# A change to a kernel

A Trainium2 kernel in raw Bass. Each change is traced through the code before it is run; then its result is given, and at the end why.

## The inputs

From the reference program:

~~~python
D_MODEL = 1024
BATCH = 1
SEQ = 256
DEPTH = 2
HEAD_DIM = 64
N_HEADS_A = 4
N_HEADS_B = 6
N_HEADS_C = 6
WIDTH_A = N_HEADS_A * HEAD_DIM
WIDTH_B = N_HEADS_B * HEAD_DIM
WIDTH_C = N_HEADS_C * HEAD_DIM
MIX_WIDTH = WIDTH_A + WIDTH_B + WIDTH_C
DIFF_DIM = HEAD_DIM // 2
ROPE_THETA = 500000.0
ROPE_FRACTION = 4
Q_BLOCK = 128
DILATED_CONFIGS = ((128, 1), (512, 4), (2048, 16))
SW_BLOCK = 64
GRID_W = 64
NA_ROWS_MAX = 8
NA_COLS = 16
D_FF_DENSE = 2816
N_EXPERTS = 8
TOP_K = 2
D_FF_EXPERT = 3584
N_DENSE = (DEPTH + 1) // 2
N_MOE = DEPTH // 2
DEEPNORM_ALPHA = (2 * DEPTH) ** 0.25
DEEPNORM_BETA = (8 * DEPTH) ** -0.25
LN_EPS = 1e-5
NEG = -1e30
kernel_name = 'hybrid_diff_dilated_natten_moe_encoder'
_drawn_inputs = setup_inputs
def setup_inputs(seed: int = 0) -> dict:
    key = jax.random.key(seed)
    ks = jax.random.split(key, 18)
    D = D_MODEL
    f32 = jnp.float32
    def nrm(k, shape, scale):
        return jax.random.normal(k, shape, f32) * scale
    col_scale = np.ones(3 * MIX_WIDTH, np.float32)
    off = 0
    for w in (WIDTH_A, WIDTH_B, WIDTH_C):
        col_scale[off + 2 * w: off + 3 * w] = DEEPNORM_BETA
        off += 3 * w
    return {
        'x': nrm(ks[0], (BATCH, SEQ, D), 1.0),
        'w_in': nrm(ks[1], (DEPTH, D, 3 * MIX_WIDTH), D ** -0.5) * jnp.asarray(col_scale),
        'w_out': nrm(ks[2], (DEPTH, MIX_WIDTH, D), MIX_WIDTH ** -0.5 * DEEPNORM_BETA),
        'beta_mix': 1.0 + nrm(ks[3], (DEPTH, MIX_WIDTH), 0.02),
        'diff_lambda': nrm(ks[4], (DEPTH, 4, DIFF_DIM), 0.1),
        'diff_norm_g': 1.0 + nrm(ks[5], (DEPTH, HEAD_DIM), 0.02),
        'na_rpb': nrm(ks[6], (DEPTH, N_HEADS_C, 2 * NA_ROWS_MAX - 1, 2 * NA_COLS - 1), 0.02),
        'ln1_g': 1.0 + nrm(ks[7], (DEPTH, D), 0.02),
        'ln1_b': nrm(ks[8], (DEPTH, D), 0.02),
        'ln2_g': 1.0 + nrm(ks[9], (DEPTH, D), 0.02),
        'ln2_b': nrm(ks[10], (DEPTH, D), 0.02),
        'ffn_w_gate': nrm(ks[11], (N_DENSE, D, D_FF_DENSE), D ** -0.5),
        'ffn_w_up': nrm(ks[12], (N_DENSE, D, D_FF_DENSE), D ** -0.5),
        'ffn_w_down': nrm(ks[13], (N_DENSE, D_FF_DENSE, D), D_FF_DENSE ** -0.5 * DEEPNORM_BETA),
        'moe_w_router': nrm(ks[14], (N_MOE, D, N_EXPERTS), D ** -0.5),
        'moe_w_gate': nrm(ks[15], (N_MOE, N_EXPERTS, D, D_FF_EXPERT), D ** -0.5),
        'moe_w_up': nrm(ks[16], (N_MOE, N_EXPERTS, D, D_FF_EXPERT), D ** -0.5),
        'moe_w_down': nrm(ks[17], (N_MOE, N_EXPERTS, D_FF_EXPERT, D), D_FF_EXPERT ** -0.5 * DEEPNORM_BETA),
    }
def setup_inputs(seed=0):
    import zlib
    import numpy as np
    out = dict(_drawn_inputs(seed))
    spreads = {}
    factors = {'beta_mix': 7.239, 'diff_lambda': 3.895, 'diff_norm_g': 8.0, 'na_rpb': 64.0}
    for name, (base, spread) in spreads.items():
        noise = np.random.default_rng([zlib.crc32(name.encode()), seed]).standard_normal(out[name].shape)
        drawn = base * np.exp(spread * noise) if base else spread * noise
        out[name] = __import__('jax').numpy.asarray(drawn.astype(out[name].dtype))
    for name, factor in factors.items():
        out[name] = (out[name] * factor).astype(out[name].dtype)
    return out
~~~

## The kernel

This version passes the check below. Parts that the changes do not touch are left out, as marked.

~~~python
from contextlib import ExitStack
import math
import numpy as np
import concourse.bass as bass
from concourse import mybir
P = 128
D = 1024
SEQ = 256
NT = SEQ // P
KT = D // P
DEPTH = 2
HD = 64
HA, HB, HC = 4, 6, 6
WA, WB, WC = HA * HD, HB * HD, HC * HD
# ... lines 15 to 18 left out
F_DENSE, F_EXP, NE = 2816, 3584, 8
# ... lines 20 to 23 left out
SMALL = P // 4
MAX_LARGE = min(NE, TOP * SEQ // (SMALL + 1))
CW = 512
# ... lines 27 to 43 left out
U_IN = 2 * IN_CHUNKS
U_OUT = D // 256
FFN_W = [CW] * (F_DENSE // CW) + [F_DENSE % CW]
U_FFN_COL = [2] * (F_DENSE // CW) + [1]
U_FFN = 2 * sum(U_FFN_COL) + F_DENSE // 256
BASE_IN = [0, U_IN + U_OUT + U_FFN]
BASE_OUT = [b + U_IN for b in BASE_IN]
# ... lines 51 to 91 left out
assert TOP * SEQ > NE * SMALL, "one expert at least is large, so that the first is"
# ... lines 93 to 109 left out
for _name, _w in (("ident", P), ("iota", P), ("before", P), ("ones", P), ("lower", NE * NE),
# ... lines 111 to 115 left out
def shape_table():
# ... lines 117 to 121 left out
    put("ident", np.eye(P))
# ... lines 123 to 147 left out
def encoder(nc, x, w_in, w_out, beta_mix, diff_lambda, diff_norm_g, na_rpb, ln1_g, ln1_b, ln2_g, ln2_b,
            ffn_w_gate, ffn_w_up, ffn_w_down, moe_w_router, moe_w_gate, moe_w_up, moe_w_down, table, out):
    ctx = ExitStack()
    with ctx:
# ... lines 152 to 159 left out
        xT_hi = sb("xT_hi", [P, KT, SEQ], F32R)
        xT_lo = sb("xT_lo", [P, KT, SEQ], F32R)
# ... lines 162 to 166 left out
        router_parts = sb("router_parts", [P, KT, 2 * NE], F32R)
# ... lines 168 to 176 left out
        with ExitStack() as s:
            proj = sb("proj", [P, NT, QKV], scope=s)
            qk_hi = sb("qk_hi", [P, 2 * KT, SEQ], F32R, scope=s)
            qk_lo = sb("qk_lo", [P, 2 * KT, SEQ], F32R, scope=s)
# ... lines 181 to 189 left out
            router = sb("router", [P, KT, NE], scope=s)
# ... lines 191 to 201 left out
        with ExitStack() as s:
            hT_hi = sb("hT_hi", [P, F_EXP // P, SEQ], F32R, scope=s)
            hT_lo = sb("hT_lo", [P, F_EXP // P, SEQ], F32R, scope=s)
            xs = sb("xs", [P, KT, SMALL], scope=s)
# ... lines 206 to 233 left out
        bank = ctx.enter_context(nc.psum_tensor("bank", [P, 8, CW], F32))
        rpb_dram = nc.dram_tensor("rpb_scratch", [DEPTH, 2, HC, 6, P], F32)
# ... lines 236 to 241 left out
        ident = const("ident")
# ... lines 243 to 247 left out
        hi_done = sem("hi_done")
# ... lines 249 to 252 left out
        t_hi = sem("t_hi")
        t_lo = sem("t_lo")
# ... lines 255 to 357 left out
            GROUPS += [(seg, kind, qt, pair) for pair in pairs]
        NG = len(GROUPS)
        SEG_END = [max(i for i, g in enumerate(GROUPS) if g[0] == seg) + 1 for seg in range(len(SEGMENTS))]
        NSEG = len(SEGMENTS)
        SUM_AT = {"a": 0, "b": 8, "c": 14}
        def prob_matrices(kind):
            return 1 if kind == "a" else 2
        def sum_column(kind, heads, i):
            return SUM_AT[kind] + (2 * heads[0] + i if kind == "a" else heads[i])
        SLOT_AT = {(4, 1): 0, (5, 0): 1, (5, 1): 2, (6, 0): 3, (6, 1): 4, (7, 0): 5, (7, 1): 6, (8, 0): 7,
                   (9, 0): 8, (9, 1): 9, (10, 0): 10, (10, 1): 11, (11, 0): 12, (11, 1): 13}
        SCORES_AT = {(3, 1): 0, (4, 0): 1, (4, 1): 2, (5, 0): 3, (5, 1): 4, (6, 0): 5, (6, 1): 6, (7, 0): 7,
                     (8, 0): 8, (8, 1): 9, (9, 0): 10, (9, 1): 11, (10, 0): 12, (10, 1): 13, (11, 0): 14, (11, 1): 15}
        EXPS_AT = {((2 * u + tt + 1) // 2, (tt + 1) % 2): a for (u, tt), a in SCORES_AT.items()}
        VALUES_AT = {(5, 0): 0, (5, 1): 1, (6, 0): 2, (6, 1): 3, (7, 0): 4, (7, 1): 5, (8, 0): 6, (8, 1): 7,
                     (9, 1): 8, (10, 0): 9, (10, 1): 10, (11, 0): 11, (11, 1): 12}
        QK_BEFORE = {(2, 1): (0, 1), (9, 1): (5,), (10, 0): (6,)}
        QK_BEHIND = {(7, 1): (2, 3), (8, 0): (4,), (11, 1): (7,)}
        QK_BANK = [2, 3, 0, 1, 2, 6, 7, 6]
# ... lines 377 to 382 stand in the diff
            if k < 2:
                return [(j, k) for j in range(4)]
            base, r = (4, k - 2) if k < 5 else (10, k - 5)
            if r < 2:
                return [(base + 3 * a + b, r) for a in range(2) for b in range(2)]
            return [(base + 3 * a + 2, tt) for a in range(2) for tt in range(NT)]
        def qk_part(t, k):
            if k < 2:
                return t[:, 0:4, k * P:(k + 1) * P]
            base, r = (4, k - 2) if k < 5 else (10, k - 5)
            v = t[:, base:base + 6, :].rearrange("p (a b) t -> p a b t", b=3)
            return v[:, :, 0:2, r * P:(r + 1) * P] if r < 2 else v[:, :, 2, :]
        def qk_psum_part(k):
            v = bank[:, QK_BANK[k], :]
            if k < 2:
                return v.rearrange("p (k t) -> p k t", t=P)
            if k in (4, 7):
                return v.rearrange("p (a t) -> p a t", a=2)
# ... lines 401 to 415 left out
        def _(sp):
            def load_tokens(tt):
                sp.dma_start(xtok[:, tt, :], x[0, tt * P:(tt + 1) * P, :]).then_inc(x_in[tt], 16)
            def load(n, src, free=None, first=True):
# ... lines 420 to 423 left out
                k = src.shape[1]
                to = raw[:, n % NR, :].rearrange("p (k n) -> p k n", k=k)
                if n in (BASE_IN[0], BASE_MOE) and first:
                    sp.dma_start(to[:, 0:k // 2, :], src[:, 0:k // 2, :]).then_inc(first_in, 16)
                    sp.dma_start(to[:, k // 2:, :], src[:, k // 2:, :]).then_inc(raw_in[n % NR], 16)
                else:
                    sp.dma_start(to, src).then_inc(raw_in[n % NR], 16)
# ... lines 431 to 436 left out
            for l in range(DEPTH):
                for u in range(U_IN):
# ... lines 439 to 442 left out
                    load(BASE_IN[l] + u, columns(w_in[l], u // 2, u % 2, 2, CW))
# ... lines 444 to 452 left out
            def expert_block(n, e, kind, c, part, free=None, first=False):
                if kind == "down":
                    src = moe_w_down[0, bass.ds(e, 1), c * 256:(c + 1) * 256, :]
                else:
                    w = moe_w_gate if kind == "gate" else moe_w_up
                    k = D // 2
                    src = w[0, bass.ds(e, 1), part * k:(part + 1) * k, c * CW:(c + 1) * CW]
                load(n, src.rearrange("o (k p) n -> p (o k) n", p=P), free, first)
            def expert_loads(units, order, e_large, e_small, off, off_l, again=None):
# ... lines 462 to 472 left out
                for j, u in enumerate(order):
                    who, i, kind, c, part = units[u]
                    if (who, i) not in experts:
                        at = sp.snap(e_large + i if who == "L" else e_small + i)
                        experts[who, i] = sp.value_load(work[0:1, bass.ds(at, 1)], min_val=0, max_val=NE - 1)
                        if j == 0:
                            first_at = at
# ... lines 480 to 517 left out
        def _(pool):
# ... lines 519 to 537 left out
            def toeplitz(l):
                pool.wait_ge(scratch_in, 32 * (l + 1))
                for rl in range(2):
                    src = bass.AP(tensor=rpb_dram, offset=(l * 2 + rl) * HC * 6 * P,
                                  ap=[[1, GRID_W], [P, HC * 6], [1, GRID_W]])
                    pool.dma_start(shifted[rl * GRID_W:(rl + 1) * GRID_W], src).then_inc(toeplitz_in, 16)
# ... lines 544 to 560 left out
            for l in range(DEPTH):
# ... lines 562 to 568 left out
                if l == 0:
                    pool.wait_ge(unit_used, BASE_IN[0] + 6)
                pool.dma_start(row[:], beta_mix[l:l + 1, :].broadcast_to([P, D])).then_inc(beta_in, 16)
                if l == 0:
                    pool.wait_ge(unit_used, BASE_IN[0] + 9)
# ... lines 574 to 583 left out
        @block.scalar
        def _(act):
            act.dma_start(tab[:, 0:P], table[:, 0:P]).then_inc(ident_in, 16)
            def split_hi(n):
                act.wait_ge(raw_in[n % NR], 16 * (n // NR + 1))
                if n >= NH:
                    act.wait_ge(unit_used, n - NH + 1)
                nc.scalar.activation(w_hi[:, n % NH, :], raw[:, n % NR, :], ACT.Copy).then_inc(hi_done, 1)
            HALVES = (slice(0, UNIT // 2), slice(UNIT // 2, UNIT))
            def first_split_hi(n, times):
                act.wait_ge(first_in, 16 * times)
                nc.scalar.activation(w_hi[:, n % NH, HALVES[0]], raw[:, n % NR, HALVES[0]], ACT.Copy).then_inc(first_hi, 1)
                act.wait_ge(raw_in[n % NR], 16 * (n // NR + 1))
                nc.scalar.activation(w_hi[:, n % NH, HALVES[1]], raw[:, n % NR, HALVES[1]], ACT.Copy).then_inc(hi_done, 1)
            def static_split(n):
                if n < BASE_MOE:
                    split_hi(n)
            def transposed(rnd, tt):
                for half in range(2):
# ... lines 603 to 609 stand in the diff
            def merged_group(l, m):
                act.wait_ge(m_psum, N_MERGED * l + m + 1)
                nc.scalar.activation(merged_part(qk_hi, m), merged_psum_part(m), ACT.Copy).then_inc(m_hi, 1)
            def proj_copy(l, u, tt):
                j = u // 2
                if tt == 0:
                    act.wait_ge(proj_psum, l * IN_CHUNKS + j + 1)
                else:
                    act.wait_ge(unit_used, BASE_IN[l] + u + 1)
                nc.scalar.activation(proj[:, tt, j * CW:(j + 1) * CW], bank[:, 6 + tt, :],
                                     ACT.Copy).then_inc(proj_in, 1)
            def exps(l, a):
                seg, kind, qt, heads = GROUPS[a]
                ga = l * NG + a
                act.wait_ge(max_done, ga + 1)
                if ga >= 2:
                    act.wait_ge(p_psum, ga - 1)
                for i in range(2):
                    at = sum_column(kind, heads, i)
                    src = bank[:, 2 * (ga % 2) + i, 0:SEQ] if kind == "a" else score[:, ga % 2, i, :]
                    ins = nc.scalar.activation(prob[:, ga % 2, i, :], src, ACT.Exp,
                                               bias=neg_max[:, ga % 4, i:i + 1],
                                               scale=DIFF ** -0.5 if kind == "a" else 1.0,
                                               accum_out=sums[:, qt, at:at + 1])
                ins.then_inc(exp_done, 1)
            def prob_copy(l, a):
# ... lines 636 to 640 left out
                nc.scalar.activation(probT[:, ga % 2, 0:n, :], bank[:, 4, 0:n * P].rearrange("p (n q) -> p n q", q=P),
                                     ACT.Copy).then_inc(p_in, 1)
# ... lines 643 to 646 left out
            def hidden_hi(c, w, cb, tts, off_c=0):
                act.wait_ge(h_psum, cb + c + 1 + off_c)
                for tt in tts:
                    n = w[c] // P
                    b = 4 + tt if len(tts) > 1 else 4 + c % 2
                    ins = nc.scalar.activation(hT_hi[:, 4 * c:4 * c + n, tt * P:(tt + 1) * P],
                                               bank[:, b, 0:w[c]].rearrange("p (k t) -> p k t", t=P), ACT.Copy)
# ... lines 654 to 672 left out
            for l in range(DEPTH):
# ... lines 674 to 680 left out
                for u in range(U_IN):
                    for tt in range(NT):
# ... lines 683 to 697 left out
                        if (u, tt) == (1, 1):
                            static_split(BASE_IN[l] + NH)
                        if 0 < u < U_IN - 1 and tt == 1:
                            static_split(BASE_IN[l] + u + NH)
# ... lines 702 to 732 left out
            def large_split(at, load, o, off, use):
                n, m = BASE_MOE + load[at[o]], BASE_MOE + o
                if o == 0 and at is LARGE_AT["trio"]:
# ... lines 736 to 741 left out
                if o >= NH:
                    act.wait_ge(unit_used, BASE_MOE + at[o - NH] + 1 + off)
                elif at is LARGE_AT["trio"]:
# ... lines 745 to 747 left out
                nc.scalar.activation(w_hi[:, m % NH, :], raw[:, n % NR, :], ACT.Copy).then_inc(hi_done, 1)
            def gathered(item):
                act.wait_ge(gather_psum, item + 1)
                nc.scalar.activation(xs[:], bank[:, 5, 0:KT * SMALL].rearrange("p (k j) -> p k j", j=SMALL),
                                     ACT.Copy).then_inc(g_in, 1)
            def small_half(c, kind, cs, used):
# ... lines 754 to 758 left out
                nc.scalar.activation(hid_s[P // 2:P, c % 2, :], bank[P // 2:P, 6 if kind == "gate" else 7, :],
                                     ACT.Copy).then_inc(s_half, 1)
# ... lines 761 to 763 left out
            def small_hidden(c, cs):
                act.wait_ge(s_psum, cs + (c + 1))
                nc.scalar.activation(hs[:, 4 * c:4 * c + 4, :],
                                     bank[:, 5, 0:4 * SMALL].rearrange("p (k j) -> p k j", j=SMALL),
                                     ACT.Copy).then_inc(s_in, 1)
# ... lines 769 to 774 left out
            def large_hidden_hi(c, tt, eb):
                act.wait_ge(e_psum, eb + (2 * c + tt + 1))
                nc.scalar.activation(hT_hi[:, 4 * c:4 * c + 4, tt * P:(tt + 1) * P],
                                     bank[:, 4, :].rearrange("p (k t) -> p k t", t=P), ACT.Copy).then_inc(e_hi, 1)
            def small_outputs(units, used):
                act.wait_ge(unit_used, used)
                nc.scalar.activation(yo[:], bank[:, small_out(units), :], ACT.Copy).then_inc(y_in, 1)
            def run_units(units, at, load, off, use, large, small):
                fix = act.snap if units is not TRIO else int
                for o in range(min(AHEAD, len(at))):
                    large_split(at, load, o, off, use)
# ... lines 786 to 788 left out
                for u, (who, i, kind, c, part) in enumerate(units):
# ... lines 790 to 804 left out
                    if u in at[0:-AHEAD]:
                        large_split(at, load, at.index(u) + AHEAD, off, use)
# ... lines 807 to 830 left out
        def _(dve):
# ... lines 832 to 834 left out
                ins.then_inc(dve_step, 1)
                dve.wait_ge(dve_step, steps[0])
            def split_lo(n, off=0):
                dve.wait_ge(hi_done, n + 1 + off)
                nc.vector.tensor_tensor(w_lo[:, n % NH, :], raw[:, n % NR, :], w_hi[:, n % NH, :].bitcast(F32),
                                        ALU.subtract).then_inc(lo_done, 1)
            HALVES = (slice(0, UNIT // 2), slice(UNIT // 2, UNIT))
            def first_split_lo(n, times):
                for half, (ready, count) in enumerate(((first_hi, times), (hi_done, n + 1))):
                    dve.wait_ge(ready, count)
                    h = HALVES[half]
                    ins = nc.vector.tensor_tensor(w_lo[:, n % NH, h], raw[:, n % NR, h], w_hi[:, n % NH, h].bitcast(F32),
                                                  ALU.subtract)
                ins.then_inc(lo_done, 1)
            def static_split(n):
                if n < BASE_MOE:
                    split_lo(n)
            def transposed(rnd, tt):
                for half in range(2):
# ... lines 854 to 860 stand in the diff
                nc.vector.tensor_tensor(qk_part(qk_lo, k), qk_psum_part(k), qk_part(qk_hi, k).bitcast(F32),
                                        ALU.subtract).then_inc(qk_lo_in, 1)
            def merged_group(l, m):
                dve.wait_ge(m_hi, N_MERGED * l + m + 1)
                nc.vector.tensor_tensor(merged_part(qk_lo, m), merged_psum_part(m), merged_part(qk_hi, m).bitcast(F32),
                                        ALU.subtract).then_inc(m_lo, 1)
            def masked_bias(l):
                dve.wait_ge(toeplitz_in, 32 * (l + 1))
                mask = const("mask_c").unsqueeze(1).broadcast_to([P, HC * 6, GRID_W])
                nc.vector.tensor_tensor(bias_c[:].rearrange("p h j c -> p (h j) c"), shifted[:, :, ::-1], mask,
                                        ALU.add).then_inc(bias_ready, 1)
            def rotary(c0, width, half, groups, name, rc, rs, chunk_count):
                dve.wait_ge(proj_in, chunk_count)
                cos = const("cos_" + name, NT, 2 * half).unsqueeze(2).broadcast_to([P, NT, groups, 2 * half])
                sin = const("sin_" + name, NT, half).unsqueeze(2).broadcast_to([P, NT, groups, half])
                v = proj[:, :, c0:c0 + groups * width].rearrange("p t (g w) -> p t g w", w=width)
                nc.vector.tensor_tensor(rc, v[:, :, :, 0:2 * half], cos, ALU.mult)
                nc.vector.tensor_tensor(rs[:, :, :, 0:half], v[:, :, :, half:2 * half], sin, ALU.mult)
                link(nc.vector.tensor_tensor(rs[:, :, :, half:2 * half], v[:, :, :, 0:half], sin, ALU.mult))
                nc.vector.tensor_tensor(v[:, :, :, 0:half], rc[:, :, :, 0:half], rs[:, :, :, 0:half], ALU.subtract)
                nc.vector.tensor_tensor(v[:, :, :, half:2 * half], rc[:, :, :, half:2 * half],
                                        rs[:, :, :, half:2 * half], ALU.add).then_inc(roped, 1)
            def split_router():
                nc.vector.tensor_copy(router_parts[:, :, 0:NE], router[:]).then_inc(wr_split, 1)
                dve.wait_ge(wr_split, 1)
                nc.vector.tensor_tensor(router_parts[:, :, NE:2 * NE], router[:], router_parts[:, :, 0:NE].bitcast(F32),
# ... lines 887 to 928 left out
            def heads_out(l, seg):
                kind, qt = SEGMENTS[seg]
                c0, w, b0 = {"a": (QA, WA, 0), "b": (QB, WB, WA), "c": (QC, WC, WA + WB)}[kind]
                at = qt * WA if kind == "a" else 0
                return qt, c0, w, b0, bank[:, 5, at:at + w].rearrange("p (h d) -> p h d", d=HD)
# ... lines 934 to 989 left out
            def normalise_halves(ln, tt, v, gains):
                halves = (slice(0, CW), slice(CW, D))
# ... lines 992 to 1009 left out
            def hidden_lo(c, w, cb, tts, off_c=0):
                dve.wait_ge(h_hi, cb + c + 1 + off_c)
                for tt in tts:
                    n = w[c] // P
                    b = 4 + tt if len(tts) > 1 else 4 + c % 2
                    at = (slice(None), slice(4 * c, 4 * c + n), slice(tt * P, (tt + 1) * P))
                    ins = nc.vector.tensor_tensor(hT_lo[at], bank[:, b, 0:w[c]].rearrange("p (k t) -> p k t", t=P),
                                                  hT_hi[at].bitcast(F32), ALU.subtract)
# ... lines 1018 to 1036 left out
            for l in range(DEPTH):
# ... lines 1038 to 1043 left out
                for u in range(U_IN):
                    for tt in range(NT):
                        if (u, tt) == (1, 1):
# ... lines 1047 to 1049 left out
                            static_split(BASE_IN[l] + NH)
# ... lines 1051 to 1072 left out
                        if 0 < u < U_IN - 1 and tt == 1:
                            static_split(BASE_IN[l] + u + NH)
# ... lines 1075 to 1093 left out
                if l == 0:
# ... lines 1095 to 1097 left out
                    norm_and_operand(1, FFN_BANKS, BASE_FFN + U_FFN - 1, 2)
            for tt in range(NT):
                for ch in range(2):
                    c = slice(ch * CW, (ch + 1) * CW)
# ... lines 1102 to 1184 left out
            def large_split(at, load, o, off, off_l):
                m = BASE_MOE + o
                if o == 0 and at is LARGE_AT["trio"]:
# ... lines 1188 to 1191 left out
                nc.vector.tensor_tensor(w_lo[:, m % NH, :], raw[:, (BASE_MOE + load[at[o]]) % NR, :],
# ... lines 1193 to 1219 left out
            def add_output(e, q, src):
                v = acc[:, q // 2, (q % 2) * CW:(q % 2 + 1) * CW]
                nc.vector.scalar_tensor_tensor(v, src, comb[:, q // 2, bass.ds(e, 1)], v, ALU.mult, ALU.add).then_inc(added, 1)
            def large_hidden_lo(c, tt, eb):
                dve.wait_ge(e_hi, eb + (2 * c + tt + 1))
                at = (slice(None), slice(4 * c, 4 * c + 4), slice(tt * P, (tt + 1) * P))
                nc.vector.tensor_tensor(hT_lo[at], bank[:, 4, :].rearrange("p (k t) -> p k t", t=P), hT_hi[at].bitcast(F32),
# ... lines 1227 to 1236 left out
            def run_units(units, at, load, off, off_l, large, small, done):
# ... lines 1238 to 1240 left out
                for o in range(min(AHEAD, len(at))):
                    large_split(at, load, o, off, off_l)
# ... lines 1243 to 1257 left out
                for u, (who, i, kind, c, part) in enumerate(units):
# ... lines 1259 to 1270 left out
                    if u in at[0:-AHEAD]:
                        large_split(at, load, at.index(u) + AHEAD, off, off_l)
# ... lines 1273 to 1310 left out
                                  dve.snap(n_trio * L_TRIO + r * L_PAIR), dve.snap(n_trio * 2 + r),
                                  dve.snap(n_trio * 3 + r), dve.snap(n_trio * 20 + r * 8 + ADDED_0))
                with dve.If(n_rest > 0):
                    with dve.Fori(0, n_rest) as i:
                        run_units(REST, LARGE_AT["rest"], LOAD_OF["rest"], dve.snap(n_trio * U_TRIO + n_pair * U_PAIR + i * U_REST), 0, 0,
                                  dve.snap(n_trio * 3 + n_pair + i), dve.snap(n_trio * 20 + n_pair * 8 + i * 4 + ADDED_0))
                dve.wait_ge(added, n_trio * 20 + n_pair * 8 + n_rest * 4 + ADDED_0)
                for tt in range(NT):
                    final_norm(tt)
        @block.tensor
        def _(pe):
            def with_hi(o, hi, lo, wh, start):
                nc.tensor.matmul(o, hi, wh, start=start, stop=False)
                nc.tensor.matmul(o, lo, wh, start=False, stop=False)
            def three(o, hi, lo, wh, wl, start, stop):
                nc.tensor.matmul(o, hi, wh, start=start, stop=False)
                nc.tensor.matmul(o, hi, wl, start=False, stop=False)
                return nc.tensor.matmul(o, lo, wh, start=False, stop=stop)
            def transpose_tile(rnd, tt, src, ready):
# ... lines 1330 to 1351 stand in the diff
                            pe.wait_ge(hi_done, n + g + 1 + off)
                        slot = (n + g) % NH
                        nk = KT // parts
                        wh = w_hi[:, slot, :].rearrange("p (k n) -> p k n", k=nk)
                        wl = w_lo[:, slot, :].rearrange("p (k n) -> p k n", k=nk)
                        t = slice(tt * P, (tt + 1) * P)
                        o = bank[:, b0 + tt, 0:width]
                        for k in range(nk):
# ... lines 1360 to 1366 stand in the diff
                            kt = part * nk + k
                            ins = nc.tensor.matmul(o, xh[:, kt, t], wl[:, k, :], start=False, stop=kt == KT - 1)
                        if tt == tts[-1]:
                            ins.then_inc(unit_used, 1)
                        if next_tile and g == after and tt != tts[-1]:
                            next_tile(tt + 1)
            def row_units(n, group, last, xh, xl, tts, banks, off=0, tile_ready=None, next_tile=None,
                          after=0):
                for tt in tts:
                    for g, i in enumerate(group):
                        if tile_ready:
                            tile_ready(tt, i * 4 // KT)
                        if tt == tts[0]:
                            pe.wait_ge(hi_done, n + g + 1 + off)
                        slot = (n + g) % NH
                        wh = w_hi[:, slot, :].rearrange("p (k n) -> p k n", k=4)
                        wl = w_lo[:, slot, :].rearrange("p (k n) -> p k n", k=4)
                        t = slice(tt * P, (tt + 1) * P)
                        for ch in range(2):
                            for k in range(2):
                                with_hi(bank[:, banks[2 * tt + ch], :], xh[:, 2 * i + k, t], xl[:, 2 * i + k, t],
                                        wh[:, 2 * k + ch, :], i == 0 and k == 0)
                        if tt == tts[0]:
                            pe.wait_ge(lo_done, n + g + 1 + off)
                        for ch in range(2):
                            for k in range(2):
                                ins = nc.tensor.matmul(bank[:, banks[2 * tt + ch], :], xh[:, 2 * i + k, t],
# ... lines 1394 to 1398 left out
                        if next_tile and g == after and tt != tts[-1]:
                            next_tile(tt + 1)
            def feed_forward(ub, w, w_col, cb, xh, xl, tts, off=0, off_c=0, first=None, gathering=None, last_added=None):
                def transposes(c):
# ... lines 1403 to 1405 left out
                    for tt in tts:
                        b = 4 + tt if len(tts) > 1 else 4 + c % 2
                        for k in range(w[c] // P):
                            ins = nc.tensor.transpose(bank[:, b, k * P:(k + 1) * P], hid[:, tt, k * P:(k + 1) * P], ident)
                    ins.then_inc(h_psum, 1)
                at = 0
                for c, parts in enumerate(w_col):
                    for kind in ("gate", "up"):
# ... lines 1414 to 1418 left out
                        if at == 0 and first:
                            column_units(ub, range(parts), parts, w[c], xh, xl, tts, b0, off, *first)
                        else:
                            for part in range(parts):
                                column_units(ub + at + part, [part], parts, w[c], xh, xl, tts, b0, off)
                        at += parts
                        if kind == "gate" and c > 0:
                            transposes(c - 1)
                n_rows = sum(w) // 256
                def bank_free(tt, half):
                    if tt == 1:
                        pe.wait_ge(hid_done, cb + len(w) + off_c)
                for group in row_groups(n_rows, tts):
                    i = group[0]
                    if i == 0:
                        pe.wait_ge(silu_done, cb + len(w) + off_c)
                    if i in (0, n_rows - 1 - (n_rows - 1) % 2):
                        pe.wait_ge(h_lo, cb + (len(w) - 1 if i == 0 else len(w)) + off_c)
                    row_units(ub + at + i, group, n_rows - 1, hT_hi, hT_lo, tts, FFN_BANKS, off,
                              bank_free if i == 0 else None)
                    if i == 0:
                        transposes(len(w) - 1)
                    if gathering and i == GATHER_AT:
# ... lines 1442 to 1448 stand in the diff
                wl = w_lo[:, slot, :].rearrange("p (k n) -> p k n", k=nk)
                if tt == 0 and n == 0:
                    pe.wait_ge(first_hi, 1)
                elif tt == 0:
                    pe.wait_ge(hi_done, n + 1)
                for k in range(nk):
# ... lines 1455 to 1463 stand in the diff
                    kt = part * nk + k
                    ins = nc.tensor.matmul(o, xT_hi[:, kt, t], wl[:, k, :], start=False, stop=kt == KT - 1)
                if tt == NT - 1:
                    ins.then_inc(unit_used, 1)
                elif part == 1:
                    ins.then_inc(proj_psum, 1)
            def out_half(l, i, tt, middle=None):
                n, last = BASE_OUT[l] + i, U_OUT - 1
                slot, t = n % NH, slice(tt * P, (tt + 1) * P)
                wh = w_hi[:, slot, :].rearrange("p (k n) -> p k n", k=4)
                wl = w_lo[:, slot, :].rearrange("p (k n) -> p k n", k=4)
                if tt == 0:
                    pe.wait_ge(hi_done, n + 1)
                for ch in range(2):
                    if i == tt == 0 and ch == 1:
                        pe.wait_ge(qk_lo_in, 8 * l + 8)
                    for k in range(2):
                        with_hi(bank[:, MIXED_BANKS[2 * tt + ch], :], qk_hi[:, 2 * i + k, t], qk_lo[:, 2 * i + k, t],
                                wh[:, 2 * k + ch, :], i == 0 and k == 0)
                    if middle and ch == 0:
                        middle()
# ... lines 1485 to 1494 left out
            def qk_group(l, k):
# ... lines 1496 to 1504 left out
                for j, (tile, tt) in enumerate(qk_tiles(k)):
                    c0 = QK_TILES[tile]
                    ins = nc.tensor.transpose(bank[:, QK_BANK[k], j * P:(j + 1) * P], proj[:, tt, c0:c0 + P], ident)
                ins.then_inc(qk_psum, 1)
            def merged_group(l, m):
                pe.wait_ge(merged, NSEG * l + m + 2)
                pe.wait_ge(p_in, l * NG + (11, 13, 16, 19, 20)[m])
                for j, (tile, tt) in enumerate(merged_tiles(m)):
                    c0 = MERGED_TILES[tile]
                    ins = nc.tensor.transpose(bank[:, 4, j * P:(j + 1) * P], proj[:, tt, c0:c0 + P], ident)
# ... lines 1515 to 1518 left out
            def scores(l, a):
# ... lines 1520 to 1525 left out
                for i, h in enumerate(heads):
# ... lines 1527 to 1529 left out
                    part = slice(base, base + size)
                    q, k = (q0 + h // 2, slice(qt * P, (qt + 1) * P)), k0 + h // 2
# ... lines 1532 to 1534 left out
            def prob_transposes(l, a):
# ... lines 1536 to 1547 left out
                for j in range(NT * prob_matrices(kind)):
                    i, kt = j // NT, j % NT
                    ins = nc.tensor.transpose(bank[:, 4, j * P:(j + 1) * P], prob[:, ga % 2, i, kt * P:(kt + 1) * P], ident)
                ins.then_inc(p_psum, 1)
            def weigh_values(l, a):
# ... lines 1553 to 1555 left out
                if seg > 0 and GROUPS[a - 1][0] != seg:
                    pe.wait_ge(o_read, l * NSEG + seg)
                if a in (0, SEG_END[1], SEG_END[3]):
                    pe.wait_ge(proj_in, l * IN_CHUNKS * NT + {0: 4, SEG_END[1]: 8, SEG_END[3]: 12}[a])
                v0 = {"a": VA, "b": VB, "c": VC}[kind]
                for i, h in enumerate(heads[0:prob_matrices(kind)]):
                    col = h * HD + (qt * WA if kind == "a" else 0)
                    for kt in range(NT):
                        ins = nc.tensor.matmul(bank[:, 5, col:col + HD], probT[:, ga % 2, i * NT + kt, :],
                                               proj[:, kt, v0 + h * HD:v0 + (h + 1) * HD],
                                               start=(kt == 0), stop=(kt == NT - 1))
                ins.then_inc(pv_done, 1)
            def token_tile(tt, kt):
                return xtok[:, tt, kt * P:(kt + 1) * P]
            pe.wait_ge(ident_in, 16)
            for l in range(DEPTH):
                tile_ready, next_tile, after = operand(
                    2 * l, token_tile,
                    lambda tt, half: (pe.wait_ge((ln_half, ln_done)[half], 2 * NT * l + tt + 1 - NT) if l
# ... lines 1575 to 1582 stand in the diff
                    for tt in range(NT):
                        if u % 2 == 0:
                            pe.wait_ge(proj_in, l * IN_CHUNKS * NT + u - 1 + tt)
                        if u == 10:
                            pe.wait_ge(qk_lo_in, 8 * l + 6 + tt)
                        m = MERGED_IN.get((u, tt))
                        column_half(BASE_IN[l] + u, u % 2, tt, 6, None if m is None else lambda: merged_group(l, m))
                        for k in QK_BEFORE.get((u, tt), ()):
                            qk_group(l, k)
                        if (u, tt) in SCORES_AT:
                            scores(l, SCORES_AT[u, tt])
                        if (u, tt) in SLOT_AT:
                            prob_transposes(l, SLOT_AT[u, tt])
                        if (u, tt) in VALUES_AT:
                            weigh_values(l, VALUES_AT[u, tt])
                        for k in QK_BEHIND.get((u, tt), ()):
                            qk_group(l, k)
                prob_transposes(l, 14)
                weigh_values(l, 13)
# ... lines 1602 to 1621 left out
                weigh_values(l, 19)
                out_half(l, 2, 0)
                merged_group(l, 4)
                out_half(l, 3, 0)
                pe.wait_ge(m_lo, N_MERGED * l + 5)
                out_half(l, 2, 1)
                out_half(l, 3, 1)
                making = operand(2 * l + 1, token_tile,
                                 lambda tt, half: pe.wait_ge((ln_half, ln_done)[half], 2 * NT * l + tt + 1), 1)
                if l == 0:
                    feed_forward(BASE_FFN, FFN_W, U_FFN_COL, 0, xT_hi, xT_lo, range(NT), first=making)
            def idle_products(count):
                for _ in range(count):
                    nc.tensor.matmul(bank[:, IDLE_BANK, :], xT_hi[:, 0, 0:P], xT_hi[:, 0:4, 0:P], start=True, stop=True)
            pe.wait_ge(wr_split, 2)
            tile_ready, next_tile, _ = making
            for tt in range(NT):
                if tt:
                    idle_products(10)
# ... lines 1641 to 1653 stand in the diff
            pe.wait_ge(consts_in, 16)
            before, ones = const("before"), const("ones")
            count, o = bank[:, 7, 0:NE], bank[:, 6, :]
            nc.tensor.matmul(count, ones, chosen[:, 0, :], start=True, stop=False)
            nc.tensor.matmul(count, ones, chosen[:, 1, :], start=False, stop=True).then_inc(count_psum, 1)
            nc.tensor.matmul(o[:, 0:NE], before, chosen[:, 0, :], start=True, stop=True)
            nc.tensor.matmul(o[:, NE:2 * NE], ones, chosen[:, 0, :], start=True, stop=False)
            nc.tensor.matmul(o[:, NE:2 * NE], before, chosen[:, 1, :], start=False, stop=True).then_inc(pos_psum, 1)
            idle_products(13)
            pe.wait_ge(routed, 1)
            n_trio = pe.value_load(work[0:1, AT_TRIO:AT_TRIO + 1], min_val=0, max_val=1)
            n_pair = pe.value_load(work[0:1, AT_PAIR:AT_PAIR + 1], min_val=0, max_val=MAX_LARGE)
            n_rest = pe.value_load(work[0:1, AT_REST:AT_REST + 1], min_val=0, max_val=NE)
            def gather(item):
                pe.wait_ge(sel_ready, item + 1)
                for kt in range(KT):
                    for tt in range(NT):
                        ins = nc.tensor.matmul(bank[:, 5, kt * SMALL:(kt + 1) * SMALL], xtok[:, tt, kt * P:(kt + 1) * P],
                                               sel[:, tt, 0:SMALL], start=(tt == 0), stop=(tt == NT - 1))
                ins.then_inc(gather_psum, 1)
            def transpose_sel():
                for tt in range(NT):
                    ins = nc.tensor.transpose(bank[:, 5, tt * P:(tt + 1) * P], sel[:, tt, :], ident)
                ins.then_inc(selT_psum, 1)
            def large_transposes(c, tt, cb, eb):
# ... lines 1679 to 1681 left out
                for k in range(4):
                    ins = nc.tensor.transpose(bank[:, 4, k * P:(k + 1) * P], hid[:, tt, k * P:(k + 1) * P], ident)
                ins.then_inc(e_psum, 1)
            def small_transposes(c):
                for k in range(4):
                    ins = nc.tensor.transpose(bank[:, 5, k * SMALL:(k + 1) * SMALL],
                                              hid_s[0:SMALL, c % 2, k * P:(k + 1) * P], ident[0:SMALL, 0:SMALL])
# ... lines 1689 to 1709 left out
            def scatter(q):
                tt, ch = q // 2, q % 2
                half = slice(ch * 2 * SMALL, (ch + 1) * 2 * SMALL)
                nc.tensor.matmul(bank[:, SCATTER_BANKS[q], :], selT[half, tt, :], yo[half, :],
                                 start=True, stop=True).then_inc(scatter_psum, 1)
            def run_units(units, load, off, off_l, use, large, small, done):
# ... lines 1716 to 1737 left out
                for u, (who, i, kind, c, part) in enumerate(units):
# ... lines 1739 to 1743 left out
                    if who == "L" and kind == "gate":
# ... lines 1745 to 1748 left out
                        column_units(m, [part], 2, CW, xT_hi, xT_lo, range(NT), 0, off_l, halves=u == 0 and units is TRIO)
                    elif who == "L" and kind == "up":
# ... lines 1751 to 1754 left out
                        column_units(m, [part], 2, CW, xT_hi, xT_lo, range(NT), NT, off_l)
# ... lines 1756 to 1833 left out
~~~

## The check

Each version is built for the chip and then run in the instruction-level simulator with its race detector on. The run must end, and the outputs must be finite and agree with the reference within bounds. A version can fail by a data race, a semaphore race, a deadlock, NaN or inf, wrong values, a read of memory that it has not written, or a refusal by the build. The simulator fills memory that was never written with NaN and refuses most reads of bytes that still belong to an earlier tile. The race detector takes semaphore waits and drains, with what follows from them, as order. Queue order serves between TensorE's matmuls and transposes, except in the row-tile case below; on another engine it does not order a compute instruction's write after an earlier compute instruction's read, whatever the distance. It also counts as data races, when nothing orders them, two engines on one PSUM bank and 32-partition quadrant, reads included; two matmuls from different row tiles of one tiling mode into one bank and quadrant; and two Pool instructions in which different Q7 cores both read or both write the same 16 partitions, the cores being counted from each operand's start partition. A wait on an engine's compute instruction covers its earlier compute instructions. Most reads of SBUF or PSUM bytes last written under another tensor's name are refused, padding included.

## Change 1, to the kernel above

~~~diff
--- before.py
+++ after.py
@@ -377,6 +377,7 @@
         MERGED_IN = {(10, 1): 0, (11, 1): 1}
         MIXED_BANKS = (7, 6, 0, 1)
         FFN_BANKS = (2, 3, 0, 1)
+        TOKEN_BANKS = (4, 5, 0, 1)
         GATE, UP = 2, 0
         N_MERGED = 5
         def qk_tiles(k):
@@ -603,7 +604,7 @@
                     g = 2 * tt + half
                     act.wait_ge(t_psum, 4 * rnd + g + 1)
                     nc.scalar.activation(xT_hi[:, 4 * half:4 * half + 4, tt * P:(tt + 1) * P],
-                                         bank[:, FFN_BANKS[g], :].rearrange("p (k t) -> p k t", t=P), ACT.Copy).then_inc(t_hi, 1)
+                                         bank[:, TOKEN_BANKS[g], :].rearrange("p (k t) -> p k t", t=P), ACT.Copy).then_inc(t_hi, 1)
             def qk_group(l, k):
                 act.wait_ge(qk_psum, 8 * l + k + 1)
                 nc.scalar.activation(qk_part(qk_hi, k), qk_psum_part(k), ACT.Copy).then_inc(qk_hi_in, 1)
@@ -854,7 +855,7 @@
                     g = 2 * tt + half
                     dve.wait_ge(t_hi, 4 * rnd + g + 1)
                     at = (slice(None), slice(4 * half, 4 * half + 4), slice(tt * P, (tt + 1) * P))
-                    nc.vector.tensor_tensor(xT_lo[at], bank[:, FFN_BANKS[g], :].rearrange("p (k t) -> p k t", t=P),
+                    nc.vector.tensor_tensor(xT_lo[at], bank[:, TOKEN_BANKS[g], :].rearrange("p (k t) -> p k t", t=P),
                                             xT_hi[at].bitcast(F32), ALU.subtract).then_inc(t_lo, 1)
             def qk_group(l, k):
                 dve.wait_ge(qk_hi_in, 8 * l + k + 1)
@@ -1330,22 +1331,23 @@
                 for half in range(2):
                     ready(half)
                     for k in range(4):
-                        ins = nc.tensor.transpose(bank[:, FFN_BANKS[2 * tt + half], k * P:(k + 1) * P], src(4 * half + k), ident)
+                        ins = nc.tensor.transpose(bank[:, TOKEN_BANKS[2 * tt + half], k * P:(k + 1) * P], src(4 * half + k), ident)
                     ins.then_inc(t_psum, 1)
             def operand(rnd, src, ready, after=0):
                 def transposed(tt):
                     transpose_tile(rnd, tt, lambda kt: src(tt, kt), lambda half: ready(tt, half))
-                def tile_ready(tt, half):
+                def high_ready(tt, half):
                     pe.wait_ge(t_hi, 4 * rnd + 2 * tt + half + 1)
+                def low_ready(tt, half):
                     pe.wait_ge(t_lo, 4 * rnd + 2 * tt + half + 1)
                 transposed(0)
-                return tile_ready, transposed, after
+                return (high_ready, low_ready), transposed, after
             def column_units(n, group, parts, width, xh, xl, tts, b0, off=0, tile_ready=None, next_tile=None,
                              after=0, halves=False):
                 for tt in tts:
                     for g, part in enumerate(group):
                         if tile_ready:
-                            tile_ready(tt, part)
+                            tile_ready[0](tt, part)
                         if tt == tts[0] and halves:
                             pe.wait_ge(first_hi, 2)
                         elif tt == tts[0]:
@@ -1360,7 +1362,14 @@
                             kt = part * nk + k
                             if tt == tts[0] and halves and k == nk // 2:
                                 pe.wait_ge(hi_done, n + g + 1 + off)
-                            with_hi(o, xh[:, kt, t], xl[:, kt, t], wh[:, k, :], kt == 0)
+                            if tile_ready:
+                                nc.tensor.matmul(o, xh[:, kt, t], wh[:, k, :], start=kt == 0, stop=False)
+                            else:
+                                with_hi(o, xh[:, kt, t], xl[:, kt, t], wh[:, k, :], kt == 0)
+                        if tile_ready:
+                            tile_ready[1](tt, part)
+                            for k in range(nk):
+                                nc.tensor.matmul(o, xl[:, part * nk + k, t], wh[:, k, :], start=False, stop=False)
                         if tt == tts[0]:
                             pe.wait_ge(lo_done, n + g + 1 + off)
                         for k in range(nk):
@@ -1442,7 +1451,7 @@
                         gathering()
             def row_groups(n, tts):
                 return [[i] for i in range(n)] if len(tts) == 1 else [[i] for i in range(n - 2)] + [[n - 2, n - 1]]
-            def column_half(n, part, tt, b, middle=None):
+            def column_half(n, part, tt, b, middle=None, low_ready=None):
                 nk = KT // 2
                 slot, t, o = n % NH, slice(tt * P, (tt + 1) * P), bank[:, b + tt, :]
                 wh = w_hi[:, slot, :].rearrange("p (k n) -> p k n", k=nk)
@@ -1455,9 +1464,16 @@
                     kt = part * nk + k
                     if tt == 0 and n == 0 and k == nk // 2:
                         pe.wait_ge(hi_done, n + 1)
-                    with_hi(o, xT_hi[:, kt, t], xT_lo[:, kt, t], wh[:, k, :], kt == 0)
+                    if low_ready:
+                        nc.tensor.matmul(o, xT_hi[:, kt, t], wh[:, k, :], start=kt == 0, stop=False)
+                    else:
+                        with_hi(o, xT_hi[:, kt, t], xT_lo[:, kt, t], wh[:, k, :], kt == 0)
                     if middle and k == 1:
                         middle()
+                if low_ready:
+                    low_ready(tt, part)
+                    for k in range(nk):
+                        nc.tensor.matmul(o, xT_lo[:, part * nk + k, t], wh[:, k, :], start=False, stop=False)
                 if tt == 0:
                     pe.wait_ge(lo_done, n + 1)
                 for k in range(nk):
@@ -1575,8 +1591,8 @@
                                       else pe.wait_ge(x_in[tt], 16)), 1 if l else 0)
                 for tt in range(NT):
                     for part in range(2):
-                        tile_ready(tt, part)
-                        column_half(BASE_IN[l] + part, part, tt, 6)
+                        tile_ready[0](tt, part)
+                        column_half(BASE_IN[l] + part, part, tt, 6, None, tile_ready[1])
                         if tt == 0 and part == after:
                             next_tile(1)
                 for u in range(2, U_IN):
@@ -1641,13 +1657,16 @@
                     next_tile(tt)
                     idle_products(3)
                 logits = bank[:, 6, tt * 2 * NE:(tt + 1) * 2 * NE]
-                for kt in range(KT):
-                    if kt % (KT // 2) == 0:
-                        tile_ready(tt, kt // (KT // 2))
-                    t = slice(tt * P, (tt + 1) * P)
-                    nc.tensor.matmul(logits, xT_hi[:, kt, t], router_parts[:, kt, :], start=kt == 0, stop=False)
-                    ins = nc.tensor.matmul(logits[:, 0:NE], xT_lo[:, kt, t], router_parts[:, kt, 0:NE], start=False,
-                                           stop=kt == KT - 1)
+                t = slice(tt * P, (tt + 1) * P)
+                for half in range(2):
+                    kts = range(half * KT // 2, (half + 1) * KT // 2)
+                    tile_ready[0](tt, half)
+                    for kt in kts:
+                        nc.tensor.matmul(logits, xT_hi[:, kt, t], router_parts[:, kt, :], start=kt == 0, stop=False)
+                    tile_ready[1](tt, half)
+                    for kt in kts:
+                        ins = nc.tensor.matmul(logits[:, 0:NE], xT_lo[:, kt, t], router_parts[:, kt, 0:NE], start=False,
+                                               stop=kt == KT - 1)
             ins.then_inc(logit_psum, 1)
             idle_products(9)
             pe.wait_ge(chosen_ready, 1)
~~~

### Trace

1. Hunks, in order.
 - New tuple `TOKEN_BANKS = (4, 5, 0, 1)`; `FFN_BANKS` stays (2, 3, 0, 1).
 - ACT `transposed`: PSUM source moves to `TOKEN_BANKS[g]`; semaphores `t_psum`, `t_hi`.
 - DVE `transposed`: same move; `t_hi`, `t_lo`, `xT_lo`.
 - PE `transpose_tile`: destination moves. `operand` splits `tile_ready` into a pair (high waits `t_hi`, low waits `t_lo`).
 - `column_units`: with `tile_ready`, all high products of a part, then the low wait, then the low products.
 - `column_half`: the same, under a new last parameter `low_ready`.
 - The layer's first loop passes the pair's members.
 - Router logits: loop split into halves, high products, low wait, low products; bank 6.

2. Agreement of the three engines. For g = 2*tt+half, PE writes, ACT reads and DVE reads `TOKEN_BANKS[...]` with the same index: g=0→4, 1→5, 2→0, 3→1. Tile 0 moves from banks 2,3 to 4,5; tile 1 stays in 0,1. The name is defined beside `FFN_BANKS`, in the same scope. The slice `bank[:, 4, :]` lies within eight banks and is read by ACT and DVE, which may read PSUM. The handshake is `t_psum` → ACT → `t_hi` → DVE → `t_lo`, so ACT and DVE never share one bank at once: DVE reads bank 4 only after ACT finished g=0, while ACT may be on bank 5.

3. Round 0 (layer 0 start). Banks 4 and 5 have no earlier user in the kernel. Next writers are `prob_transposes` at (4,1) into bank 4 and `weigh_values` at (5,0) into bank 5. Before those, PE has passed `tile_ready[1](0, 0)` and `(0, 1)`, i.e. `t_lo` ≥ 1 and 2, which imply the ACT reads too. Closed. Tile 1's banks 0,1 are first reused by `scores` at (3,1), after `t_lo` ≥ 4.

4. Round 1 (before the FFN). Who used banks 4 and 5 last? Bank 4 holds `merged_group` transposes, read by ACT (`m_hi`) and DVE (`m_lo`). PE issues `pe.wait_ge(m_lo, N_MERGED * l + 5)` before `out_half(l, 2, 1)`, ahead of `operand`. The probability copies out of bank 4 are covered by `p_in` ≥ l*NG+20 inside `merged_group(l, 4)`. Bank 5 holds attention values read through `heads_out`; `merged_group(l, 4)` waits `merged` ≥ NSEG*l+6. The left-out lines hide the `merged` increment itself, but the normalised tokens awaited by `ready` come from output products of all merged heads, so those reads precede `ln_half` in any case. Bank 4 and bank 5 are free.

5. Round 1, gate. Question: does the early gate product in bank 2, now issued before `t_lo`, meet a reader? Gate uses b0=GATE=2, so tile 0 writes bank 2 and tile 1 bank 3. Before the change these banks held token transposes, and the `t_lo` wait protected them. Now tile 0's transposes are in 4,5, and the older contents of 2,3 are scores, consumed before the mixing output and thus before `ln_half`. DVE meanwhile reads banks 4,5 or, for tile 1's norm, mixed banks 0,1. No shared bank.
 The first `up` unit writes banks 0 and 1. It follows the whole gate call, in which `tile_ready[1](1, 0)` and `(1, 1)` waited `t_lo` for tile 1. `transposes(0)` writes banks 4 and 5 only after the second gate, also later than every `t_lo` wait. Closed.

6. Round 2 (layer 1 start). Banks 4 and 5 held hidden transposes of the FFN, last for chunk 5 (256 wide). Are their reads finished? The wait `h_lo` at `n_rows - 1 - (n_rows - 1) % 2` = 10 is never the first index of a group, since the groups are 0..8 and [9,10]; that wait does not serve here. The order comes otherwise: `ready` waits `ln_half` before bank 4 and `ln_done` before bank 5. Normalisation is DVE work that consumes the down-projection result, which itself consumes `hT_lo`; `hidden_lo` is an earlier DVE instruction, and the check states that a wait on an engine's compute instruction covers its earlier compute instructions. `hidden_lo` itself waited `h_hi`, so ACT's reads are covered. Closed, correcting the idea that the row-group wait is needed.
 Banks 2,3 now keep FFN outputs of tile 0 until `qk_group` writes bank 2 at (2,1). PE has by then waited `ln_done` for both tiles, after DVE read them. Tile 1's transposes into 0,1 still wait for tile 1's `ln_half`, as the FFN outputs there require.

7. Round 3 (experts). Banks 4,5 are free by step 4 with l=1. `IDLE_BANK` is left out. Could it be 4 or 5? `idle_products(10)` runs at tt=1, after tile 0's logits waited low for both halves, so no reader of 4,5 remains. Could it be 0 or 1? `idle_products(3)` straight after `next_tile(1)` would collide with ACT in the old code just the same, and that placement is unchanged. Later gathers into bank 5 and expert transposes into bank 4 stand behind all `t_lo` waits.

8. Arithmetic of `column_units` in the first gate: parts=2, nk=4. Part 0 issues hi kt 0..3 with `start=kt == 0`, waits low, issues lo kt 0..3 with wh k 0..3, then hi·wl. Part 1 does kt 4..7, none starting; `stop` falls on kt=7 of the wl loop. The product set is unchanged. The Trainium skill's PSUM page says a `first_mm` clears written bits over its whole bank; here only the first product of bank 2+tt does so. The interposed `next_tile(1)` transposes go to banks 0,1, so they do not disturb the open sum. `first` unpacks to pair, transposed, after, matching `*first`. `row_units` receives `bank_free`, still a plain callable.

9. `column_half`, n=0, tt=0: `first_hi` ≥ 1, hi kt 0,1; at k=2 `hi_done` ≥ 1, hi kt 2,3; then `low_ready(0, 0)` and lo kt 0..3, all of whose weights are present. Units 2..11 leave `low_ready` None and take `with_hi`, keeping `middle` at k==1. The call `column_half(..., 6, None, tile_ready[1])` fits the parameter order. The last first-loop trip (tt=1, part=1) waits `t_hi` and `t_lo` ≥ 8l+4 in both layers, since 4*rnd with rnd=2l gives 8l.

10. Could the swapped wait order stall? PE now waits `hi_done` before `t_lo`, formerly after. The DVE instruction that raises `t_lo` itself waits only for `t_hi`, and ACT's splits use increments of earlier units. PE still passes every earlier wait and issues `next_tile(1)` at the same point, so no new cycle appears.

11. Router: `range(0, 4)` then `range(4, 8)`. Hi products write 16 columns, start only at kt=0; lo products add to the first 8. The last `ins` is lo kt=7 with stop, and `logit_psum` is attached to it. Tile 1's start clears bank 6's written bits after tile 0's sum is complete, and clears no data. Closed.

12. Every low operand `xT_lo` is read only after its own `t_lo` count. The riskiest new access is the transpose into banks 4,5 at rounds 1 and 2; `pe.wait_ge(m_lo, N_MERGED * l + 5)` and the `ln_half`/`ln_done` waits in `ready` close it. No fault stands in the printed lines; the expectation is a pass, with the hidden lines as the remaining risk.

Verdict before the run: it passes the check (chance of passing: 91 in 100).

### Result

The version passed the check. It also gave the right result on a Trainium2 chip.

## Why change 1 passed

A near version failed with a data race:

~~~text
PsumBankConflict: PSUM bank conflict (core 0): PE WRITE(bank) and the earlier DVE READ(bank) both use PSUM bank 2, partitions 0-31, and nothing orders them: the earlier instruction is DVE instruction #155 and engine PE is only synchronized with DVE instructions through #153.
Prior Instruction I-4542 : DVE TensorTensor wait:S[t_hi]>=5 out=[dt.float32r@xT_lo_set:[[2048, 128], [256, 4], [1, 128]]] in=[dt.float32@bank_set+1024:[[4096, 128], [1, 512]], dt.float32@xT_hi_set:[[2048, 128], [256, 4], [1, 128]]] op=AluOpType.subtract  update:S[t_lo]++1
[cut]
~~~

From that version to this one:

~~~diff
--- before.py
+++ after.py
@@ -378,4 +378,5 @@
         MIXED_BANKS = (7, 6, 0, 1)
         FFN_BANKS = (2, 3, 0, 1)
+        TOKEN_BANKS = (4, 5, 0, 1)
         GATE, UP = 2, 0
         N_MERGED = 5
@@ -604,5 +605,5 @@
                     act.wait_ge(t_psum, 4 * rnd + g + 1)
                     nc.scalar.activation(xT_hi[:, 4 * half:4 * half + 4, tt * P:(tt + 1) * P],
-                                         bank[:, FFN_BANKS[g], :].rearrange("p (k t) -> p k t", t=P), ACT.Copy).then_inc(t_hi, 1)
+                                         bank[:, TOKEN_BANKS[g], :].rearrange("p (k t) -> p k t", t=P), ACT.Copy).then_inc(t_hi, 1)
             def qk_group(l, k):
                 act.wait_ge(qk_psum, 8 * l + k + 1)
@@ -855,5 +856,5 @@
                     dve.wait_ge(t_hi, 4 * rnd + g + 1)
                     at = (slice(None), slice(4 * half, 4 * half + 4), slice(tt * P, (tt + 1) * P))
-                    nc.vector.tensor_tensor(xT_lo[at], bank[:, FFN_BANKS[g], :].rearrange("p (k t) -> p k t", t=P),
+                    nc.vector.tensor_tensor(xT_lo[at], bank[:, TOKEN_BANKS[g], :].rearrange("p (k t) -> p k t", t=P),
                                             xT_hi[at].bitcast(F32), ALU.subtract).then_inc(t_lo, 1)
             def qk_group(l, k):
@@ -1331,5 +1332,5 @@
                     ready(half)
                     for k in range(4):
-                        ins = nc.tensor.transpose(bank[:, FFN_BANKS[2 * tt + half], k * P:(k + 1) * P], src(4 * half + k), ident)
+                        ins = nc.tensor.transpose(bank[:, TOKEN_BANKS[2 * tt + half], k * P:(k + 1) * P], src(4 * half + k), ident)
                     ins.then_inc(t_psum, 1)
             def operand(rnd, src, ready, after=0):
~~~

The early products were the danger. PE starts them after `t_hi` and the weight waits, without `t_lo`, while DVE may still read the token transposes to form `xT_lo`. In the layer's first loop and in the router they go to banks 6 and 7, or 6. The first gate unit uses b0 `GATE, UP = 2, 0`, so tile 0 goes to bank 2 and tile 1 to bank 3.

In the near version the transposes lay in `FFN_BANKS = (2, 3, 0, 1)`, so tile 0's first half was read from bank 2. The message names that DVE read: `t_hi` at least 5 is `4 * rnd + g + 1` with rnd 1 and g 0, and offset 1024 is bank 2 of 512 columns. PE was synchronized with DVE only through #153, and the reader is #155. The writer is likely the first gate product; the message does not name that line.

`TOKEN_BANKS = (4, 5, 0, 1)`, used by all three engines, moves tile 0 away. The deciding rule, that two engines on one PSUM bank and quadrant need order, is in the check and in the Trainium skill's PSUM page. Banks 0 and 1 stay safe: the `up` unit follows a gate call that has passed `tile_ready[1](tt, part)` for both tiles. Banks 4 and 5 are free behind `pe.wait_ge(m_lo, N_MERGED * l + 5)` and the `ln_half`/`ln_done` waits.

The trace in hindsight. The forecast was right. One detail is false: step 8 speaks of an open sum when `next_tile(1)` runs in `column_units`. `making` has `after` 1, the last part, so tile 0's sum has already ended there; the conclusion stands. Step 5 decided it: it asked whether the early gate product in bank 2 meets a reader, and found that the old `t_lo` wait had protected that bank and that tile 0 now sits in 4 and 5. The near version's message confirms this.

Recounted: step 6's eleven row units give groups 0 to 8 and [9, 10], so index 10 never leads a group; step 9's `8l + 4` holds.

Steps 4, 5 and 7 leaned partly on left-out lines: the `merged` increment, the lines that set b0 and the earlier scores' banks, and `IDLE_BANK`. The pass settles for the checker that none of these gave a conflict; it does not print them. The chip's right result is a separate run.

To carry over. When a matmul is let start before the last reader of a staging PSUM bank is awaited, check whether its output bank is that staging bank, since the removed wait may have protected the bank as well as the operand.
